# A change to a kernel

A Trainium2 kernel in raw Bass. Each change is traced through the code before it is run; then its result is given, and at the end why.

## The inputs

From the reference program:

~~~python
D_MODEL = 2048
BATCH = 1
SEQ = 256
DEPTH = 1
DEC_BATCH = 8
DEC_SEQ = 8
PAST_LEN = 2048
PAGE_SIZE = 128
N_META = 16
MIX_WIDTH = D_MODEL
GLA_WIDTH = MIX_WIDTH // 2
GLA_HEADS = 4
GLA_DV = GLA_WIDTH // GLA_HEADS
GLA_DK = GLA_DV // 2
GLA_KEY_WIDTH = GLA_HEADS * GLA_DK
GLA_RANK = 16
GLA_GATE_NORM = 16.0
GLA_CHUNK = 64
S5_WIDTH = MIX_WIDTH - GLA_WIDTH
S5_GROUP = 16
S5_GROUPS = S5_WIDTH // S5_GROUP
S5_STATE = 64
N_GROUPS = 4
EXPERTS_PER_GROUP = 8
N_EXPERTS = N_GROUPS * EXPERTS_PER_GROUP
EXPERT_HIDDEN = D_MODEL // 4
TOP_K = 2
EXPERT_BLOCK = 128
EPS = 1e-6
IN_COLS = 2 * GLA_KEY_WIDTH + 2 * GLA_WIDTH + GLA_RANK + S5_WIDTH
kernel_name = 'hymba_gla_s5_hmoe_step'
~~~

The reference program's inputs, by name, type and shape:

~~~text
x_prompt: float32 [1, 256, 2048]
x_sample: float32 [8, 8, 2048]
state_gla: float32 [1, 8, 4, 128, 256]
state_s5_re: float32 [1, 8, 64, 64]
state_s5_im: float32 [1, 8, 64, 64]
meta: float32 [16, 2048]
g_mix: float32 [1, 2048]
w_in: float32 [1, 2048, 4112]
w_gk2: float32 [1, 16, 512]
b_gk: float32 [1, 512]
g_gla: float32 [1, 4, 256]
lam_re: float32 [1, 64, 64]
lam_im: float32 [1, 64, 64]
log_dt: float32 [1, 64]
s5_b_re: float32 [1, 64, 64, 16]
s5_b_im: float32 [1, 64, 64, 16]
s5_c_re: float32 [1, 64, 16, 64]
s5_c_im: float32 [1, 64, 16, 64]
d_skip: float32 [1, 64, 16]
w_glu: float32 [1, 1024, 1024]
b_glu: float32 [1, 1024]
w_out: float32 [1, 2048, 2048]
g_ffn: float32 [1, 2048]
w_rg: float32 [1, 2048, 4]
b_rg: float32 [1, 4]
w_re: float32 [1, 4, 2048, 8]
b_re: float32 [1, 4, 8]
w_gate: float32 [1, 32, 2048, 512]
w_up: float32 [1, 32, 2048, 512]
w_down: float32 [1, 32, 512, 2048]
g_final: float32 [2048]
~~~

## The kernel

This version passes the check below. Parts that the changes do not touch are left out, as marked.

~~~python
import math
from contextlib import ExitStack
import concourse.bass as bass
from concourse import mybir
F32 = mybir.dt.float32
I32 = mybir.dt.int32
U32 = mybir.dt.uint32
BF16 = mybir.dt.bfloat16
ALU = mybir.AluOpType
ACT = mybir.ActivationFunctionType
AX = mybir.AxisListType
D = 2048
# ... lines 13 to 17 left out
TO = SEQ + NS
XT_ROWS = T // 3
XW = 256
H, DK, DV = 4, 128, 256
# ... lines 22 to 24 left out
LC = 4
NCK, NPC, NCO, MC = T // LC, NPRE // LC, TO // LC, N_META // LC
NB = NJ // 4
CL = 32
NCP = (NPRE + CL - 1) // CL
PADT = NCP * CL - NPRE
NCS = NS // CL
NCH = NCP + NCS
SPC = CL // DSEQ
NG, EPG, NE, HID = 4, 8, 32, 512
CAP = 32
EPR = 4
SLOTS = EPR * CAP
NA = 2 * TO
NOVF = (NA - 1) // (CAP + 1)
NROUND = NE // EPR
# ... lines 41 to 43 left out
EPS = 1e-6
# ... lines 45 to 50 left out
NO_ROW = 4096
ARENA = 53188
TILES = ([("u", c) for c in range(8)] + [("a", 0)] + [("q", h) for h in range(4)] + [("k", h) for h in range(4)]
         + [("v", m) for m in range(8)] + [("r", m) for m in range(2)] + [("gk", h) for h in range(4)]
         + [("r", m) for m in range(2, 8)] + [("glu", c) for c in range(8)])
TIDX = {t: i for i, t in enumerate(TILES)}
# ... lines 57 to 74 left out
    def sync(self):
        if self.n:
            self.eng.wait_ge(self.sem, self.n)
class Region:
    def __init__(self, arena, start, size):
        self.arena, self.at, self.end = arena, start, start + size
# ... lines 81 to 94 left out
def build(nc, A):
    ctx = ExitStack()
    with ctx:
        def sem(name):
            return ctx.enter_context(nc.semaphore(name))
        arena = ctx.enter_context(nc.sbuf_tensor("arena", [128, ARENA], F32))
        ps = ctx.enter_context(nc.psum_tensor("ps", [128, 8, 512], F32))
        SIZE_A, SIZE_B, SIZE_C, SIZE_D = 24576, 8192, 5120, 12288
# ... lines 103 to 122 left out
        rT = ra.take(8, TO)
# ... lines 124 to 141 left out
        o_all = Region(arena, at_u, 2688).take(NCH - 1, DV)
# ... lines 143 to 146 left out
        Psel = r.take(3, SLOTS)
# ... lines 148 to 151 left out
        fold, slotL = r.take(128), r.take(128)
# ... lines 153 to 156 left out
        xcol, wrow, wq, rowf, rowc = r.take(1), r.take(1), r.take(1), r.take(1), r.take(1)
# ... lines 158 to 162 left out
        GUs = r.take(HID)
        Hs = r.take(4, CAP)
        HT = r.take(4, CAP)
# ... lines 166 to 168 left out
        mixT = Region(arena, at_c, SIZE_C).take(16, TO)
# ... lines 170 to 173 left out
        row_scale, tok = r.take(128), r.take(3, 2)
# ... lines 175 to 196 left out
        S = r.take(H, DV)
# ... lines 198 to 218 left out
        ident = r.take(128)
# ... lines 220 to 254 left out
        ssum = r.take(16)
# ... lines 256 to 331 left out
        st_added = sem("st_added")
        o_sqrt = sem("o_sqrt")
        o_rstd = sem("o_rstd")
        o_scaled = sem("o_scaled")
        o_turned = sem("o_turned")
        mix_gla = sem("mix_gla")
# ... lines 338 to 360 left out
        weights_used = sem("weights_used")
# ... lines 362 to 368 left out
        gu_copied = sem("gu_copied")
        gu_turned = sem("gu_turned")
        silu_ready = sem("silu_ready")
        hid_ready = sem("hid_ready")
# ... lines 373 to 378 left out
        last_added = sem("last_added")
# ... lines 380 to 382 left out
        fin_ss = [sem(f"fin_ss{t}") for t in range(3)]
        fin_rstd = [sem(f"fin_rstd{t}") for t in range(3)]
# ... lines 385 to 388 left out
        wq_ready = sem("wq_ready")
        rowf_ready = sem("rowf_ready")
# ... lines 391 to 398 left out
        XB = (2, 3, 5, 6)
        OB = ((0, 1, 4), (5, 6, 4))
        FB = (5, 7)
        TR = [128, 128, 64]
# ... lines 403 to 408 left out
        def st_count(c):
            return 2 * min(c, NCP) + 2 * SPC * max(c - NCP, 0)
# ... lines 411 to 415 left out
        def gate_up(i):
            return ps[:, 1, 256 * (i % 2):256 * (i % 2) + 256].rearrange("p (k x t) -> p k x t", k=4, x=2)
# ... lines 418 to 421 left out
        def _(sp):
# ... lines 423 to 426 left out
            def load_chunk(n):
                kind, i = CHUNKS[n]
                if n >= 2:
# ... lines 430 to 432 left out
                    else:
                        sp.wait_ge(proj_done, TIDX[(k0, 2 * i0 + 1)] + 1)
                if kind == "glu":
                    src, dst = w_glu[:, :, 256 * i:256 * i + 256], ring[n % 2][:, 0:2048]
                elif kind == "out":
                    src, dst = w_out[:, :, 256 * i:256 * i + 256], ring[n % 2]
                else:
                    c0 = COL0[kind] + 256 * i
                    src, dst = w_in[:, :, c0:c0 + 256], ring[n % 2]
# ... lines 442 to 446 left out
                sp.dma_start(dst.rearrange("p (k n) -> p k n", n=256), src).then_inc(ring_loaded[n % 2], 16)
# ... lines 448 to 479 left out
            for n in range(2, CIDX[("out", 2)]):
# ... lines 481 to 486 left out
                if n == CIDX[("glu", 2)]:
                    sp.wait_ge(proj_done, TIDX[("glu", 0)])
# ... lines 489 to 491 left out
            def expert_weights(e, first, pieces, fine=False):
                step = 1 if fine else 2
                for j in pieces[::step]:
                    if j < 8:
                        name, at = ("w_gate", "w_up")[j // 2 % 2], 2 * (j // 4) + j % 2
                        src, used = A[name][0].rearrange("e (p k) n -> e p (k n)", k=KT), 4 * (j // 4) + 2 * (j % 2) + 2
                    else:
                        src, at, used = A["w_down"][0].rearrange("e (p k) n -> e p (k n)", k=4), j - 8, j + 1
                    if not fine:
                        used += 2 if j < 8 else 1
                    if first is not None:
                        sp.wait_ge(weights_used, 12 * first + (used - 12))
# ... lines 504 to 506 left out
            sp.wait_ge(st_added, 2 * st_count(NCH))
# ... lines 508 to 511 left out
            def store_rows(c):
                cols = slice(256 * c, 256 * c + 256)
                sp.wait_ge(h_added, 3 * c + 2)
                sp.dma_start(hn_rows[0:SEQ, cols].rearrange("(t p) d -> p t d", p=128), hrow[:, 0:2, cols]).then_inc(hn_stored, 16)
                sp.wait_ge(h_added, 3 * c + 3)
                sp.dma_start(hn_rows[SEQ:TO, cols], hrow[0:NS, 2, cols]).then_inc(hn_stored, 16)
            for i in range(2, 8):
                load_chunk(CIDX[("out", i)])
                if i == 2:
                    sp.wait_ge(mix_gla, 2 * (NCH - 1))
# ... lines 522 to 570 left out
            for t in range(3):
                sp.wait_ge(fin_ready, t + 1)
                sp.dma_start(outs[t], hn[0:TR[t], t, :]).then_inc(y_stored, 16)
            sp.wait_ge(y_scattered, 32)
        @block.gpsimd
        def _(pool):
# ... lines 577 to 585 left out
            keep(ident, [[1, 128]], 0, -1).then_inc(ident_made, 1)
# ... lines 587 to 698 left out
            def cols(tab, a, b):
# ... lines 700 to 752 left out
            for r_, name in enumerate(("re", "im")):
                pool.dma_start(A[f"new_s5_{name}_prompt"].rearrange("l b (j g) p -> (l b j) (g p)", g=2),
                               hlT[0:NJ, 3 * r_, :]).then_inc(stores, 16)
                dst = A[f"new_s5_{name}_sample"].rearrange("l b (j g) p -> (l b j) (g p)", g=2)
                for m in range(2):
                    pool.dma_start(dst[128 * m:128 * m + 128, :], hlT[:, 3 * r_ + 1 + m, :]).then_inc(stores, 16)
            pool.wait_ge(st_added, 2 * st_count(NCH))
# ... lines 760 to 812 left out
            for x in range(4):
                pool.dma_start(gfinX[CAP * x:CAP * x + CAP], A["g_final"][512 * x:512 * x + 512]
                               .rearrange("(a d) -> a d", a=1).broadcast_to([CAP, 512])).then_inc(gains_loaded, 16)
# ... lines 816 to 841 left out
        def _(act):
# ... lines 843 to 849 left out
            def load_table(func):
                st.sync()
                st(sc.activation(warm, ident[0:1, 0:1], func))
# ... lines 853 to 865 left out
            def root(t):
                act.wait_ge(xn_rstd, 2 * t + 1)
                sc.activation(xss[0:XT_ROWS, t:t + 1], xss[0:XT_ROWS, t:t + 1], ACT.Sqrt).then_inc(xn_sqrt, 1)
# ... lines 869 to 916 left out
            def read_y(c):
                act.wait_ge(h_used, c + 1)
                for q in range(4):
                    for i in range(LC):
                        at = zT[32 * q:32 * q + 32, c, i:TO:LC]
                        y = sc.activation(at, ps[32 * i:32 * i + 32, YB[c % 2], NCO * q:NCO * q + NCO], ACT.Copy)
                y.then_inc(y_read, 1)
            def evacuate(p):
# ... lines 925 to 937 left out
                elif kind in "qkv":
# ... lines 939 to 944 left out
                    if kind == "v":
                        h_, dst = i // 2, vT[:, i % 2].rearrange("p c (h i) -> p c h i", i=CL)
                    else:
                        h_, dst = i, kT
# ... lines 949 to 958 left out
                elif kind == "r":
                    sc.activation(rT[:, i, :], src[:, 0:TO], ACT.Silu).then_inc(proj_read, 1)
# ... lines 961 to 964 left out
            def gates():
                act.wait_ge(rotated, 2 * NB)
                act.wait_ge(proj_read, TIDX[("gk", 3)] + 1)
# ... lines 968 to 981 left out
            def copy_v(c):
                act.wait_ge(front_done, c + 1)
                if c >= 2:
                    act.wait_ge(st_done, st_count(c - 1))
                sc.activation(Vn[c % 2], ps[:, 4, 0:DV], ACT.Copy).then_inc(v_copied, 1)
            def read_o(c):
                if c >= 1:
                    act.wait_ge(o_done, c)
                    st(sc.activation(junk, ps[:, 6, 0:DV], ACT.Square, accum_out=gss[:, c - 1:c]))
                    sc.activation(o_all[:, c - 1, :], ps[:, 6, 0:DV], ACT.Copy).then_inc(o_read, 1)
            def scale_o(chunks):
                for c in chunks:
                    sc.activation(o_all[:, c, :], o_all[:, c, :], ACT.Copy, scale=gss[:, 16 + c:17 + c]).then_inc(o_scaled, 1)
            for p in range(len(TILES)):
# ... lines 996 to 1018 left out
                if TILES[p] == ("glu", 5):
                    act.wait_ge(o_sqrt, 1)
                    sc.activation(gss[:, 0:NCH - 1], gss[:, 0:NCH - 1], ACT.Sqrt).then_inc(o_sqrt, 1)
# ... lines 1022 to 1037 left out
            for i in range(8):
                for t in range(3):
# ... lines 1040 to 1042 left out
                    sc.activation(hjunk[0:TR[t]], hrow[0:TR[t], t, 256 * i:256 * i + 256], ACT.Square,
                                  accum_out=ssp[0:TR[t], t, i:i + 1]).then_inc(h_ss, 1)
# ... lines 1045 to 1050 left out
            sc.activation(hss[:, 0:3], hss[:, 0:3], ACT.Sqrt).then_inc(h_rstd, 1)
# ... lines 1052 to 1055 left out
            for i in range(2):
                act.wait_ge(ex_in, i + 1)
                x_ = (x4.rearrange("p t g -> p (t g)"), x1.rearrange("p t g -> p (t g)"))[i]
                sc.activation(x_, x_, ACT.Exp).then_inc(ex_out, 1)
            def expert(m, i, inputs, last=False, ending=False):
                n = EPR * m + i
                if isinstance(n, int) and n == 0:
                    act.wait_ge(small_done, 1)
                act.wait_ge(gu_turned, n + 1)
                sc.activation(Hs, gate_up(i)[:, :, 0, :], ACT.Silu).then_inc(silu_ready, 1)
                if last:
                    return
                first = isinstance(m, int) and m == 0
                if first and i == 0:
                    return
                act.wait_ge(weights_used, 12 * (n + 1))
                if ending:
                    sc.activation(Os3[0:64], ps[0:64, 6, :], ACT.Copy).then_inc(out_a, 2)
                    return
                if not first:
                    act.wait_ge(sc_done, 6 * m)
                for i_ in (0, 1) if first and i == 1 else (i,):
                    for x in range(2):
                        sc.activation(Os[CAP * i_:CAP * i_ + CAP, 512 * x:512 * x + 512],
                                      ps[CAP * x:CAP * x + CAP, 6 + i_ % 2, :], ACT.Copy).then_inc(out_a, 1)
# ... lines 1081 to 1090 left out
            expert(0, 2, None)
            expert(0, 3, 1)
            n_over = act.value_load(novf[0:1, 0:1], min_val=0, max_val=NOP)
            with act.Fori(1, NROUND - 1) as m:
                expert(m, 0, None)
                expert(m, 1, None)
                expert(m, 2, None)
                expert(m, 3, m + 1)
            with act.If(n_over > 0):
                with act.Fori(0, NOP) as o:
                    expert(o + (NROUND - 1), 0, o + (NROUND - 1))
                    for i in range(1, EPR):
                        expert(o + (NROUND - 1), i, None)
                act.nop()
            def token_root(t):
                act.wait_ge(last_added, 2 * (t + 1))
                sc.activation(hn[0:TR[t], t, :], hrow[0:TR[t], t, :], ACT.Square, accum_out=ssum[0:TR[t], 8 + t:9 + t])\
                  .then_inc(fin_rstd[t], 1)
                act.wait_ge(fin_ss[t], 1)
                sc.activation(ssum[0:TR[t], 8 + t:9 + t], ssum[0:TR[t], 8 + t:9 + t], ACT.Sqrt).then_inc(fin_rstd[t], 1)
            m_last = n_over + (NROUND - 1)
            expert(m_last, 0, m_last)
            copy_gains((0, 1, 2, 3))
            expert(m_last, 1, None)
            expert(m_last, 2, None, False, True)
            load_table(ACT.Sqrt)
# ... lines 1117 to 1126 stand in the diff
            act.wait_ge(yq_root, 1)
            sc.activation(ssq[:, 1:2], ssq[:, 1:2], ACT.Sqrt).then_inc(yq_root, 1)
        @block.vector
        def _(dve):
            ve = nc.vector
            st = Steps(dve, dve_steps)
            def mean(t):
                v = xss[0:XT_ROWS, t:t + 1]
                dve.wait_ge(xn_sq, t + 1)
                ve.tensor_scalar(v, v, 1.0 / D, EPS, ALU.mult, ALU.add).then_inc(xn_rstd, 1)
# ... lines 1137 to 1139 left out
            def part(n):
                t, g = n // 4, n % 4
                dve.wait_ge(xn_turned, n + 1)
                ve.tensor_tensor(xnT[:, 4 * g:4 * g + 4, XT_ROWS * t:XT_ROWS * t + XT_ROWS],
                                 ps[:, XB[n % 4], 0:4 * XT_ROWS].rearrange("p (k t) -> p k t", k=4),
# ... lines 1145 to 1235 left out
            def kernel_blocks(c):
# ... lines 1237 to 1250 left out
                for i in range(1, 3):
                    for i_ in range(i):
                        at = 32 * (3 - i + i_)
# ... lines 1254 to 1324 left out
            dve.wait_ge(proj_read, TIDX[("gk", 3)] + 1)
# ... lines 1326 to 1352 left out
            ve.tensor_tensor(bp, bc(lastp, 2, CL), bp, ALU.subtract).then_inc(gate_b, 1)
# ... lines 1354 to 1359 left out
            def front(c):
# ... lines 1361 to 1365 left out
                if c >= 1:
                    dve.wait_ge(st_done, st_count(c))
# ... lines 1368 to 1379 left out
            def add_states(c, which=None):
                sample = c >= NCP
                for s_ in which or range(SPC if sample else 1):
                    dve.wait_ge(st_done, st_count(c) + (4 * (s_ // 2) + 3 + s_ % 2 if sample else 2))
                    for h_ in range(H):
                        b_, at = state_bank(c, s_, h_)
                        if sample:
                            dst = sstate[c - NCP][:, s_, h_]
                            dcol = eb[:, c, h_, DSEQ * s_ + DSEQ - 1:DSEQ * s_ + DSEQ]
                        else:
                            dst, dcol = S[:, h_], eb[:, c, h_, CL - 1:CL]
                        if c == 0 and h_ == 0:
                            dve.wait_ge(masks_made, 3)
                        if h_ == 0 and c >= 1:
                            dve.wait_ge(st_added, 2 * st_count(c))
                        ve.scalar_tensor_tensor(out=dst, in0=dst, scalar=dcol, in1=ps[:, b_, at:at + DV], op0=ALU.mult,
                                                op1=ALU.add).then_inc(st_added, 1)
            def gate_s5(c):
                dve.wait_ge(proj_read, TIDX[("glu", c)] + 1)
                dve.wait_ge(z_ready, 1)
                ve.tensor_tensor(mixT[:, 8 + c, :], glu_t[c % 2], zT[:, c, :], ALU.mult).then_inc(mix_s5, 1)
            for c in range(NCH - 1):
# ... lines 1402 to 1404 left out
                if kind == "glu":
                    gate_s5(i)
                    m = slice(2 * i, 2 * i + 2)
                    st(ve.tensor_tensor(rT[:, m], rT[:, m], bc(ggla[:, m].unsqueeze(2), 2, TO), ALU.mult))
            front(NCH - 1)
            add_states(NCH - 1, range(2))
            dve.wait_ge(o_read, NCH - 1)
            g10 = gss[:, 0:NCH - 1]
            ve.tensor_scalar(g10, g10, 1.0 / DV, EPS, ALU.mult, ALU.add).then_inc(o_sqrt, 1)
            gate_s5(4)
# ... lines 1415 to 1430 stand in the diff
                    dve.wait_ge(wout_done, 3 * i + t + 1)
                    if t < 2:
                        d_ = hrow[:, t, 256 * i:256 * i + 256]
                        ve.tensor_tensor(d_, d_, ps[:, OB[i % 2][t], 0:256], ALU.add).then_inc(h_added, 1)
                    else:
# ... lines 1436 to 1442 left out
            for t in range(3):
                st(ve.tensor_reduce(hss[0:TR[t], t:t + 1], ssp[0:TR[t], t, :], AX.X, ALU.add))
            st.sync()
            ve.tensor_scalar(hss[:, 0:3], hss[:, 0:3], 1.0 / D, EPS, ALU.mult, ALU.add).then_inc(h_rstd, 1)
# ... lines 1447 to 1449 left out
            ve.reciprocal(tok[:, :, 1], hss[:, 0:3]).then_inc(h_rstd, 1)
# ... lines 1451 to 1523 left out
            ve.tensor_scalar(rowid, ps[:, 1, 0:1], -1.0, float(NO_ROW), ALU.mult, ALU.add).then_inc(row_known, 1)
# ... lines 1525 to 1562 left out
            def spread_copies():
                for i, dst in enumerate((slotB, ewtB)):
                    dve.wait_ge(spread_done, i + 1)
                    ve.tensor_copy(dst, ps[:, 4 + 2 * i:6 + 2 * i, 0:TO]).then_inc(spread_copied, 1)
            def way_back(m, column=slotp):
# ... lines 1568 to 1572 left out
                else:
                    dve.wait_ge(whalf, m)
                    ve.tensor_scalar(slotp, slotp, float(SLOTS), None, ALU.add).then_inc(wstep, 1)
# ... lines 1576 to 1582 left out
            def add_part(m, i, last=False):
                t, j = i // 2, i % 2
                b_ = 4 - 2 * j
                dve.wait_ge(sc_done, 6 * m + i + (7 if last else 1))
                d_ = hrow[0:TR[t], t, 1024 * j:1024 * j + 1024]
                ve.tensor_tensor(d_, d_, ps[0:TR[t], b_:b_ + 2, :].rearrange("p b c -> p (b c)"), ALU.add)\
                    .then_inc(last_added if last else sc_added, 1)
            def expert(m, i, inputs, ahead=None, sel=None, column=slotp, ending=False):
                n, first = EPR * m + i, isinstance(m, int) and m == 0
# ... lines 1592 to 1596 left out
                if back:
                    if ahead is not None:
                        name_row(ahead)
                    add_part(m - 1, 0)
                    add_part(m - 1, 1)
                if ending:
                    for x in range(4):
# ... lines 1604 to 1612 stand in the diff
                    add_part(m - 1, 2)
                    add_part(m - 1, 3)
                if i and inputs is not None:
                    x_parts(inputs)
                dve.wait_ge(silu_ready, n + 1)
                ve.tensor_tensor(HT, Hs, gate_up(i)[:, :, 1, :], ALU.mult)\
                    .then_inc(hid_ready, 1)
# ... lines 1620 to 1625 stand in the diff
                    way_back(m, column)
                elif sel is not None and not start:
                    select(sel)
                if start:
                    return
# ... lines 1631 to 1636 stand in the diff
                for i_ in (0, 1) if late else (i,):
                    for x in range(2, 4):
                        ve.tensor_copy(Os[CAP * i_:CAP * i_ + CAP, 512 * x:512 * x + 512],
                                       ps[CAP * x:CAP * x + CAP, 6 + i_ % 2, :]).then_inc(out_b, 1)
                if late:
# ... lines 1642 to 1644 left out
            def name_row(m):
                dve.wait_ge(rows_named, m + 1)
                ve.tensor_scalar(row_scale, ident, ps[:, 3, 1:2], None, ALU.mult)
                ve.tensor_scalar(rowid, ps[:, 3, 0:1], -1.0, float(NO_ROW), ALU.mult, ALU.add).then_inc(row_known, 1)
# ... lines 1649 to 1651 left out
            def x_parts(m, to=xT):
# ... lines 1653 to 1657 left out
                for i in range(4):
# ... lines 1659 to 1661 left out
                    ve.tensor_tensor(to[:, 4 * i:4 * i + 4], ps[:, 2 + i % 2, :].rearrange("p (k t) -> p k t", k=4),
                                     bc(gT[:, 4 * i:4 * i + 4].unsqueeze(2), 2, SLOTS), ALU.mult)\
                      .then_inc((xT_a, xT_b)[i % 2], 1)
            def select(m):
                dve.wait_ge(p_ready, 3 * m)
                ve.tensor_scalar(slot, slot, float(SLOTS), None, ALU.add).then_inc(p_step, 1)
                dve.wait_ge(p_step, m)
                for t in range(3):
                    ve.tensor_scalar(Psel[:, t], slot, destf[:, t, 0:1], None, ALU.is_equal).then_inc(p_half, 1)
                dve.wait_ge(p_half, 3 * m + 3)
                for t in range(3):
                    ve.scalar_tensor_tensor(out=Psel[:, t], in0=slot, scalar=destf[:, t, 1:2], in1=Psel[:, t],
                                            op0=ALU.is_equal, op1=ALU.add).then_inc(p_ready, 1)
            expert(0, 0, 0, None, 1)
            expert(0, 1, None, 1)
            expert(0, 2, None)
            expert(0, 3, 1, None, 2)
            dve.wait_ge(hn_ready, 3)
            n_over = dve.value_load(novf[0:1, 0:1], min_val=0, max_val=NOP)
            with dve.Fori(1, NROUND - 1) as m:
                expert(m, 0, None, m + 1)
                expert(m, 1, None)
                expert(m, 2, None)
                expert(m, 3, m + 1, None, m + 2)
            dve.wait_ge(whalf, NROUND - 1)
            st(ve.tensor_scalar(slotp, slotp, float(SLOTS), None, ALU.add))
            st.sync()
            with dve.If(n_over > 0):
                with dve.Fori(0, NOP) as o:
                    expert(o + (NROUND - 1), 0, o + NROUND, None, o + (NROUND + 1))
# ... lines 1692 to 1702 stand in the diff
                ve.scalar_tensor_tensor(out=hn[rr, t, :], in0=hrow[rr, t, :], scalar=ssum[rr, 12 + t:13 + t],
                                        in1=gfin[rr], op0=ALU.mult, op1=ALU.mult).then_inc(fin_ready, 1)
            m_last = n_over + (NROUND - 1)
            dve.wait_ge(rconst, 2)
            expert(m_last, 0, None, None, None, slotq)
            dve.wait_ge(wsel_ready, m_last + 1)
            ve.tensor_reduce(wrow, Wsel, AX.X, ALU.add).then_inc(wrow_ready, 1)
            ve.scalar_tensor_tensor(out=Wh, in0=slotB, scalar=slot3, in1=ewtB, op0=ALU.is_equal, op1=ALU.mult)\
                .then_inc(whalf, 1)
            dve.wait_ge(whalf, m_last + 2)
            ve.tensor_tensor(Wsel3, Wh[:, 0], Wh[:, 1], ALU.add).then_inc(wsel_ready, 1)
            expert(m_last, 1, None)
            dve.wait_ge(p_ready, 3 * (m_last + 2))
            for t in range(3):
                ve.tensor_scalar(Psel[:, t], slotL, destf[:, t, 0:1], None, ALU.is_equal).then_inc(p_half, 1)
            dve.wait_ge(p_half, 3 * (m_last + 3))
            for t in range(3):
                ve.scalar_tensor_tensor(out=Psel[:, t], in0=slotL, scalar=destf[:, t, 1:2], in1=Psel[:, t],
                                        op0=ALU.is_equal, op1=ALU.add).then_inc(p_ready, 1)
            expert(m_last, 2, None, None, None, slotp, True)
            n = EPR * m_last + (EPR - 1)
# ... lines 1724 to 1734 stand in the diff
            ve.tensor_copy(row_p, rowf).then_inc(rows_ready, 1)
            ve.tensor_scalar(rowc, rowf, 4.0 * SEQ, 4.0 * NO_ROW, ALU.is_lt, ALU.mult).then_inc(rowf_ready, 1)
            dve.wait_ge(rowf_ready, 3)
# ... lines 1738 to 1749 stand in the diff
            ve.scalar_tensor_tensor(out=yq, in0=ps[:, 7, :], scalar=wq, in1=hsel, op0=ALU.mult, op1=ALU.add)\
                .then_inc(yq_ready, 1)
            dve.wait_ge(yq_folded, 1)
            ve.tensor_scalar(ssq[:, 1:2], ps[:, 1, 2:3], 1.0 / D, EPS, ALU.mult, ALU.add).then_inc(yq_root, 1)
            dve.wait_ge(yq_root, 2)
# ... lines 1755 to 1761 left out
        def _(pe):
# ... lines 1763 to 1765 left out
            for r_ in range(2):
                te.transpose(ps[:, 4, NJ * r_:NJ * r_ + NJ], lam_ld[:, r_, :], ident[0:NJ, 0:NJ])
            pe.wait_ge(ldt_spread, 1)
            te.transpose(ps[:, 4, 2 * NJ:3 * NJ], ldt_x.rearrange("j g p -> j (g p)"), ident[0:NJ, 0:NJ]).then_inc(prm_turned, 1)
            def repeat_turns(count):
                for k in range(count):
                    te.transpose(ps[:, 7, 0:XT_ROWS], xr[:, 1, k % KT:D:KT], ident[0:XT_ROWS, 0:XT_ROWS])
# ... lines 1773 to 1822 left out
            def s5_in(c):
# ... lines 1824 to 1826 left out
                te.transpose(ps[:, YB[c % 2], TO:TO + 128], KT_, ident).then_inc(pad_turned, 1)
# ... lines 1828 to 1850 left out
            def gla_front(c):
# ... lines 1852 to 1860 left out
                if c > NCP:
                    pe.wait_ge(st_added, 2 * st_count(c))
# ... lines 1863 to 1867 left out
            def gla_back(c):
# ... lines 1869 to 1873 left out
                if c >= 1:
                    pe.wait_ge(st_added, 2 * st_count(c))
# ... lines 1876 to 1879 left out
                if c:
                    te.matmul(ps[:, 6, 0:DV], PTm[c % 2], Vn[c % 2], start=True, stop=False, skip_group_check=True)
                    for s_ in range(SPC if sample else 1):
                        for h_ in range(H):
                            rows = slice(CL * h_, CL * h_ + CL)
                            lhs = qexp[:, h_, s_, :] if sample else qT[:, c, h_, :]
                            rhs = sstate[c - NCP][:, s_, h_] if sample else S[:, h_]
                            last = s_ == (SPC if sample else 1) - 1
                            mm = te.matmul(ps[rows, 6, 0:DV], lhs, rhs, start=False, stop=last, skip_group_check=True)
# ... lines 1889 to 1891 left out
                else:
                    pe.wait_ge(st_done, st_count(c) + 1)
                    states(c, 0, (2, 3)).then_inc(st_done, 1)
            def states(c, s_, heads):
                for h_ in heads:
                    rows = slice(CL * h_, CL * h_ + CL)
                    b_, at = state_bank(c, s_, h_)
                    mm = te.matmul(ps[:, b_, at:at + DV], Kexp[rows, s_, :], Vn[c % 2][rows], start=True, stop=True)
                return mm
            def sample_states(c, s_):
                if s_:
                    pe.wait_ge(st_added, 2 * st_count(c) + 2 * H)
                n = st_count(c) + 2 * s_
                states(c, s_, (0, 1)).then_inc(st_done, 1)
                states(c, s_ + 1, (0, 1)).then_inc(st_done, 1)
                pe.wait_ge(st_done, n + 1)
# ... lines 1908 to 1914 stand in the diff
                    if GLA_BACK[c] == h_:
                        gla_back(c)
                    if GLA_FRONT[c] == h_:
                        gla_front(c)
            for p, (kind, i) in enumerate(TILES):
# ... lines 1920 to 1926 left out
                n = CIDX[(kind, i // 2)] if kind in ("u", "q", "k", "v", "r", "glu") else None
                if n is not None and n >= 1 and i % 2 == 0:
                    pe.wait_ge(ring_loaded[n % 2], 16 * (n // 2 + 1))
                if kind == "glu" and i == 0:
# ... lines 1931 to 1933 left out
                kt = 8 if kind == "glu" else 1 if kind == "gk" else KT
                if kind == "gk":
                    pe.wait_ge(proj_read, TIDX[("a", 0)] + 1)
                for k in range(kt):
# ... lines 1938 to 1954 left out
                    else:
                        w = ring[n % 2][:, 0:256 * kt].rearrange("p (k n) -> p k n", n=256)[:, k, 128 * (i % 2):128 * (i % 2) + 128]
                        x = zT[:, k, :] if kind == "glu" else xnT[:, k, N_META:T] if kind in "qr" else xnT[:, k, :]
                        o = out if kind not in ("q", "r", "glu") else out[:, 0:TO]
                        mm = te.matmul(o, w, x, start=(k == 0), stop=(k == kt - 1))
                    if p == 0 and k % 4 == 3 and k < 15:
                        mm.then_inc(raw_read, 1)
# ... lines 1962 to 1976 stand in the diff
                te.transpose(ps[0:NJ, 2 + r_, 0:128], hl[:, r_, 0, :], ident)
                for m in range(2):
                    mm = te.transpose(ps[:, 2 + r_, 128 + 128 * m:256 + 128 * m],
                                      hl[:, r_, 1 + 4 * m:5 + 4 * m, :].rearrange("p s j -> p (s j)"), ident)
                mm.then_inc(hl_turned, 1)
            def turn_h(i):
# ... lines 1983 to 1987 left out
                for k in range(2):
                    for t in range(2):
                        te.transpose(ps[:, 2 + k, 128 * t:128 * t + 128],
                                     hrow[:, t, 256 * i + 128 * k:256 * i + 128 * k + 128], ident)
                pe.wait_ge(h_added, 3 * i + 3)
                for k in range(2):
                    te.transpose(ps[:, 2 + k, SEQ:TO], hrow[0:NS, 2, 256 * i + 128 * k:256 * i + 128 * k + 128],
                                 ident[0:NS, 0:NS]).then_inc(hn_turned, 1)
            def logits(i):
                pe.wait_ge(wr_ready, 2)
                pe.wait_ge(hnT_ready, 2 * i + 2)
                for k in range(2):
                    mm = te.matmul(ps[64 * k:64 * k + NL, 7, 0:TO], Wr[:, 2 * i + k, :], hT[i % 2][:, k, :],
# ... lines 2001 to 2007 stand in the diff
                w = ring[n % 2].rearrange("p (k n) -> p k n", n=256)
                for t in range(3):
                    if t == 2 and i:
# ... lines 2011 to 2024 stand in the diff
                    if i and t == 1:
                        logits(i - 1)
            def stay_busy(count, cols=512):
                for k in range(count):
                    te.matmul(ps[:, 5, 0:cols], ident, hrow[:, k % 2, 0:cols], start=True, stop=True)
# ... lines 2030 to 2034 left out
            for t in range(3):
                mm = te.transpose(ps[0:TR[t], 4, NL * t:NL * t + NL], logT[:, 0, 128 * t:128 * t + TR[t]], ident[0:NL, 0:NL])
# ... lines 2037 to 2039 left out
            for t in range(4):
                for t2 in range(min(t + 1, 3)):
                    mm = te.matmul(ps[:, 4, NE * t:NE * t + NE], (tri16 if t2 == t else ones16)[0:TR[t2]], M01[0:TR[t2], t2, :],
# ... lines 2043 to 2101 left out
            def add_back(m, i):
                t, j = i // 2, i % 2
                if i == 0:
                    pe.wait_ge(out_a, 2 * EPR * (m + 1))
                    pe.wait_ge(out_b, 2 * EPR * (m + 1))
# ... lines 2107 to 2113 left out
            def add_back_pair(m, i):
                t, j = i // 2, i % 2
                if i == 0:
                    pe.wait_ge(gfin_ready, 4)
                    pe.wait_ge(sc_added, 6 * m)
                    pe.wait_ge(out_a, 2 * EPR * m + 4)
                    pe.wait_ge(out_b, 2 * EPR * m + 4)
                    pe.wait_ge(wsel_ready, m + 1)
                elif t == 1:
                    pe.wait_ge(sc_added, 6 * m + i - 1)
                for x in range(2):
                    mm = te.matmul(ps[0:TR[t], 4 - 2 * j + x, :], Wsel[0:2 * CAP, 128 * t:128 * t + TR[t]],
                                   Os[0:2 * CAP, 1024 * j + 512 * x:1024 * j + 512 * x + 512], start=True, stop=True)
                mm.then_inc(sc_done, 1)
            def add_back_third(m, i):
                t, j = i // 2, i % 2
                if i == 0:
                    pe.wait_ge(out_a, 2 * EPR * m + 6)
                    pe.wait_ge(out_b, 2 * EPR * m + 6)
# ... lines 2133 to 2135 left out
                else:
                    pe.wait_ge(last_added, i - 1)
                for x in range(2):
                    g = slice(CAP * (2 * j + x), CAP * (2 * j + x) + CAP)
                    mm = te.matmul(ps[0:TR[t], 4 - 2 * j + x, :], Wsel3[g, 128 * t:128 * t + TR[t]], Os3[g, :],
                                   start=True, stop=True)
# ... lines 2142 to 2154 stand in the diff
                                       hrow[0:TR[t], t, 512 * x:512 * x + 512], start=(t == 0), stop=(t == 2))
                mm.then_inc(hsel_done, 1)
            def spread_gains(quarters):
                pe.wait_ge(gains_loaded, 7 * 16)
                for x in quarters:
                    if x >= 2:
                        pe.wait_ge(gfin_ready, x - 1)
                    te.matmul(ps[:, 2 + x % 2, :], ones[CAP * x:CAP * x + 1, :], gfinX[CAP * x:CAP * x + 1, :],
                              start=True, stop=True).then_inc(gains_spread, 1)
            def expert(m, i, inputs, ahead=None, turned=None, over=False, ending=False):
                n, first = EPR * m + i, isinstance(m, int) and m == 0
# ... lines 2166 to 2169 left out
                last = ending and i == EPR - 1
# ... lines 2171 to 2176 left out
                    pe.wait_ge(xT_a, 2 * rows + 2)
                    pe.wait_ge(xT_b, 2 * rows + 2)
                for q in range(4):
                    if start:
                        pe.wait_ge((xT_a, xT_b)[q % 2], q // 2 + 1)
# ... lines 2182 to 2189 stand in the diff
                    elif last or late or (first and i == 2 and q == 1):
                        loads = (3 if q == 1 else 2) if last else n
                        pe.wait_ge(piece_loaded[2 * q - 1], 16 * loads)
                        pe.wait_ge(piece_loaded[2 * q + 1], 16 * loads)
                    for k in range(2):
                        if ending and i == 2 and q == 3 and k == 1:
                            pe.wait_ge(sc_added, 6 * m + 4)
                        for x in range(4):
                            up, at = x // 2, 2 * k + x % 2
                            mm = te.matmul(ps[CAP * x:CAP * x + CAP, 0, :], xt[:, 4 * q + at, CAP * i:CAP * i + CAP],
                                           (next_first[up] if late and q == 0 else wpiece[4 * (q // 2) + 2 * up + q % 2])
                                           [:, HID * at:HID * at + HID],
                                           start=(q == 0 and k == 0), stop=(q == 3 and k == 1))
                        if k == 1:
                            mm.then_inc(weights_used, 2)
# ... lines 2205 to 2211 left out
                            pe.wait_ge(row_known, ahead + 1)
                        add_back(m - 1, 1)
                    if ending and i == 1 and q in (1, 2):
                        pe.wait_ge(sc_added, 6 * m)
                        spread_gains((2 * q - 2, 2 * q - 1))
# ... lines 2217 to 2225 stand in the diff
                elif i and inputs is not None:
                    turn_rows(inputs)
                pe.wait_ge(gu_copied, n + 1)
                if start:
                    pe.wait_ge(rconst, 2)
                for k in range(4):
                    at = 256 * (i % 2) + 2 * CAP * k
# ... lines 2233 to 2238 stand in the diff
                pe.wait_ge(hid_ready, n + 1)
                if first and i == 2:
                    pe.wait_ge(spread_copied, 2)
                if not first or i >= 2:
                    pe.wait_ge(out_a, 2 * (n - 1))
                    pe.wait_ge(out_b, 2 * (n - 1))
                for k in range(4):
                    if k % 2 == 0:
                        pe.wait_ge(piece_loaded[8 + k], 16 * (n + 1))
                    elif last or (late and k == 3):
                        pe.wait_ge(piece_loaded[8 + k], 32 if last and k == 3 else 16)
                    for x in range(4):
                        mm = te.matmul(ps[CAP * x:CAP * x + CAP, 6 + i % 2, :], HT[:, k, :],
# ... lines 2252 to 2257 stand in the diff
            expert(0, 0, 0)
            expert(0, 1, None, 1)
            expert(0, 2, None)
            expert(0, 3, 1)
            pe.wait_ge(small_done, 1)
            n_over = pe.value_load(novf[0:1, 0:1], min_val=0, max_val=NOP)
            with pe.Fori(1, NROUND - 1) as m:
                expert(m, 0, None, m + 1)
                expert(m, 1, None)
                expert(m, 2, None)
                expert(m, 3, m + 1)
            with pe.If(n_over > 0):
                with pe.Fori(0, NOP) as o:
                    for i in range(EPR):
                        expert(o + (NROUND - 1), i, None, None, o + NROUND, True)
                pe.nop()
            for i in range(EPR):
                expert(n_over + (NROUND - 1), i, None, None, NROUND - 1, False, True)
            pe.wait_ge(yq_ss, 1)
            te.matmul(ps[:, 1, 2:3], fold, ssq[:, 0:1], start=True, stop=True).then_inc(yq_folded, 1)
# ... lines 2278 to 2299 left out
~~~

## The check

Each version is built for the chip and then run in the instruction-level simulator with its race detector on. The run must end, and the outputs must be finite and agree with the reference within bounds. A version can fail by a data race, a semaphore race, a deadlock, NaN or inf, wrong values, a read of memory that it has not written, or a refusal by the build. The simulator fills memory that was never written with NaN and refuses most reads of bytes that still belong to an earlier tile.

## Change 1, to the kernel above

~~~diff
--- before.py
+++ after.py
@@ -1117,10 +1117,10 @@
             for t in range(3):
                 token_root(t)
             load_table(ACT.Silu)
+            expert(m_last, 3, None, True)
+            load_table(ACT.Sqrt)
             act.wait_ge(hsel_done, 1)
             sc.activation(hsel, ps[:, 6, :], ACT.Copy).then_inc(hsel_copied, 1)
-            expert(m_last, 3, None, True)
-            load_table(ACT.Sqrt)
             act.wait_ge(yq_ready, 1)
             act.wait_ge(sc_done, 6 * m_last + 12)
             sc.activation(Os[:, 0:512], yq, ACT.Square, accum_out=ssq[:, 0:1]).then_inc(yq_ss, 1)
@@ -1415,16 +1415,19 @@
             dve.wait_ge(o_sqrt, 2)
             ve.reciprocal(gss[:, 16:16 + NCH - 1], g10).then_inc(o_rstd, 1)
             add_states(NCH - 1, range(2, SPC))
-            for i in range(5, 8):
-                gate_s5(i)
-            st.sync()
-            for c in range(NCH - 1):
-                for hf in range(2):
-                    n = 2 * c + hf
-                    dve.wait_ge(o_turned, n + 1)
-                    dst = mixT[:, hf:8:2, CL * c:CL * c + CL]
-                    ve.tensor_tensor(dst, ps[:, XB[n % 4], 0:128].rearrange("p (h i) -> p h i", i=CL),
-                                     rT[:, hf:8:2, CL * c:CL * c + CL], ALU.mult).then_inc(mix_gla, 1)
+            def mix_o(chunks):
+                for c in chunks:
+                    at, cols = 256 * (c % 2), slice(CL * c, CL * c + CL)
+                    dve.wait_ge(o_turned, 10 if c == 4 else 4 * (c // 2) + 4)
+                    ve.tensor_tensor(mixT[:, 0:8, cols].rearrange("p (h f) i -> p f h i", f=2),
+                                     ps[:, 2 + c // 2, at:at + 256].rearrange("p (f h i) -> p f h i", f=2, i=CL),
+                                     rT[:, 0:8, cols].rearrange("p (h f) i -> p f h i", f=2), ALU.mult).then_inc(mix_gla, 2)
+            gate_s5(5)
+            gate_s5(6)
+            st.sync()
+            mix_o(range(5))
+            gate_s5(7)
+            mix_o(range(5, NCH - 1))
             dve.wait_ge(res_loaded, 48)
             for i in range(8):
                 for t in range(3):
@@ -1604,9 +1607,6 @@
                         add_part(m, x)
                 dve.wait_ge(weights_used, 12 * n + 8)
                 ve.tensor_copy(GUs, ps[:, 0, :]).then_inc(gu_copied, 1)
-                if ending:
-                    add_part(m, 4)
-                    add_part(m, 5)
                 if start:
                     select(sel)
                 if back:
@@ -1620,6 +1620,8 @@
                 if back:
                     add_part(m - 1, 4)
                     add_part(m - 1, 5)
+                if ending:
+                    add_part(m, 4)
                 if late:
                     to_diagonals()
                 elif back:
@@ -1631,6 +1633,7 @@
                 dve.wait_ge(weights_used, 12 * (n + 1))
                 if ending:
                     ve.tensor_copy(Os3[64:128], ps[64:128, 6, :]).then_inc(out_b, 2)
+                    add_part(m, 5)
                     return
                 if not first:
                     dve.wait_ge(sc_done, 6 * m)
@@ -1692,11 +1695,13 @@
                     for i in range(1, EPR):
                         expert(o + (NROUND - 1), i, None)
                 dve.nop()
+            def last_mean(t):
+                x_ = ssum[0:TR[t], 8 + t:9 + t]
+                dve.wait_ge(fin_rstd[t], 1)
+                ve.tensor_scalar(x_, x_, 1.0 / D, EPS, ALU.mult, ALU.add).then_inc(fin_ss[t], 1)
             def last_norm(t):
                 rr = slice(0, TR[t])
                 x_ = ssum[rr, 8 + t:9 + t]
-                dve.wait_ge(fin_rstd[t], 1)
-                ve.tensor_scalar(x_, x_, 1.0 / D, EPS, ALU.mult, ALU.add).then_inc(fin_ss[t], 1)
                 dve.wait_ge(fin_rstd[t], 2)
                 ve.reciprocal(ssum[rr, 12 + t:13 + t], x_).then_inc(fin_ss[t], 1)
                 dve.wait_ge(fin_ss[t], 2)
@@ -1724,11 +1729,20 @@
             for x in range(6):
                 add_part(m_last, x, True)
             dve.wait_ge(gfin_ready, 4)
+            last_mean(0)
             last_norm(0)
+            last_mean(1)
+            last_mean(2)
+            dve.wait_ge(weights_used, 12 * n + 8)
+            ve.tensor_copy(GUs, ps[:, 0, :]).then_inc(gu_copied, 1)
             last_norm(1)
+            dve.wait_ge(silu_ready, n + 1)
+            ve.tensor_tensor(HT, Hs, gate_up(EPR - 1)[:, :, 1, :], ALU.mult)\
+                .then_inc(hid_ready, 1)
+            last_norm(2)
             dve.wait_ge(rows_named, NROUND + 1)
-            ve.tensor_copy(wq, ps[:, 1, 1:2]).then_inc(wq_ready, 1)
-            ve.tensor_scalar(rowf, ps[:, 1, 0:1], -4.0, 4.0 * NO_ROW, ALU.mult, ALU.add).then_inc(rowf_ready, 1)
+            ve.tensor_copy(wq, ps[:, 3, 1:2]).then_inc(wq_ready, 1)
+            ve.tensor_scalar(rowf, ps[:, 3, 0:1], -4.0, 4.0 * NO_ROW, ALU.mult, ALU.add).then_inc(rowf_ready, 1)
             dve.wait_ge(rowf_ready, 1)
             ve.tensor_tensor(rowf, rowf, xcol, ALU.add).then_inc(rowf_ready, 1)
             dve.wait_ge(rowf_ready, 2)
@@ -1738,12 +1752,6 @@
             ve.tensor_tensor(rowc, rowc, rowf, ALU.add).then_inc(rowf_ready, 1)
             dve.wait_ge(rowf_ready, 4)
             ve.tensor_scalar(row_s, rowc, -4.0 * SEQ, None, ALU.add).then_inc(rows_ready, 1)
-            last_norm(2)
-            dve.wait_ge(weights_used, 12 * n + 8)
-            ve.tensor_copy(GUs, ps[:, 0, :]).then_inc(gu_copied, 1)
-            dve.wait_ge(silu_ready, n + 1)
-            ve.tensor_tensor(HT, Hs, gate_up(EPR - 1)[:, :, 1, :], ALU.mult)\
-                .then_inc(hid_ready, 1)
             dve.wait_ge(hsel_copied, 1)
             dve.wait_ge(wq_ready, 1)
             dve.wait_ge(weights_used, 12 * (n + 1))
@@ -1908,7 +1916,17 @@
                 states(c, s_, (2, 3)).then_inc(st_done, 1)
                 pe.wait_ge(st_done, n + 2)
                 states(c, s_ + 1, (2, 3)).then_inc(st_done, 1)
+            def turn_o(chunks):
+                for c in chunks:
+                    for hf in range(2):
+                        at = 256 * (c % 2) + 128 * hf
+                        te.transpose(ps[:, 2 + c // 2, at:at + 128], o_all[:, c, 128 * hf:128 * hf + 128], ident)\
+                          .then_inc(o_turned, 1)
             def gla_half(h_):
+                if h_ == 2 * TIDX[("glu", 7)] + 1:
+                    pe.wait_ge(st_added, 2 * st_count(NCH))
+                    pe.wait_ge(o_scaled, 5)
+                    turn_o(range(5))
                 for c in range(NCH):
                     if c >= NCP and GLA_BACK[c] + 1 == h_:
                         sample_states(c, 2)
@@ -1962,15 +1980,9 @@
                     if p == 0 and k == 3:
                         spread_rstd()
                 mm.then_inc(proj_done, 1)
-            pe.wait_ge(st_added, 2 * st_count(NCH))
-            for c in range(NCH - 1):
-                pe.wait_ge(o_scaled, c + 1)
-                for hf in range(2):
-                    n = 2 * c + hf
-                    if n >= 4:
-                        pe.wait_ge(mix_gla, n - 3)
-                    te.transpose(ps[:, XB[n % 4], 0:128], o_all[:, c, 128 * hf:128 * hf + 128], ident).then_inc(o_turned, 1)
-            pe.wait_ge(mix_gla, 2 * (NCH - 1) - 2)
+            pe.wait_ge(mix_gla, 10)
+            pe.wait_ge(o_scaled, NCH - 1)
+            turn_o(range(5, NCH - 1))
             pe.wait_ge(hl_saved, 2 * NB)
             pe.wait_ge(st_added, 2 * st_count(NCH))
             for r_ in range(2):
@@ -2001,7 +2013,6 @@
                                    start=(i == 0), stop=(i == 7), skip_group_check=True)
                 return mm
             pe.wait_ge(mix_s5, 8)
-            pe.wait_ge(mix_gla, 2 * (NCH - 1))
             for i in range(8):
                 n = CIDX[("out", i)]
                 pe.wait_ge(ring_loaded[n % 2], 16 * (n // 2 + 1))
@@ -2011,14 +2022,17 @@
                         pe.wait_ge(h_added, 3 * i)
                     elif i >= 2:
                         pe.wait_ge(h_added, 3 * (i - 2) + t + 1)
-                    for m in range(16):
+                    for k in range(16):
+                        m = (8 + k) % 16
+                        if i == 0 and t == 0 and m == 0:
+                            pe.wait_ge(mix_gla, 2 * (NCH - 1))
                         if t < 2:
                             mm = te.matmul(ps[:, OB[i % 2][t], 0:256], mixT[:, m, 128 * t:128 * t + 128], w[:, m, :],
-                                           start=(m == 0), stop=(m == 15))
+                                           start=(k == 0), stop=(k == 15))
                         else:
                             for x in range(2):
                                 mm = te.matmul(ps[NS * x:NS * x + NS, OB[i % 2][t], 0:128], mixT[:, m, SEQ:TO],
-                                               w[:, m, 128 * x:128 * x + 128], start=(m == 0), stop=(m == 15))
+                                               w[:, m, 128 * x:128 * x + 128], start=(k == 0), stop=(k == 15))
                     mm.then_inc(wout_done, 1)
                     if i and t == 0:
                         turn_h(i - 1)
@@ -2142,13 +2156,13 @@
                 mm.then_inc(sc_done, 1)
             def take_rows(m):
                 pe.wait_ge(p_ready, 3 * (m + 3))
+                pe.wait_ge(last_added, 6)
                 for t in range(3):
-                    te.matmul(ps[:, 1, 0:1], Psel[0:TR[t], t, :], tok[0:TR[t], t, 0:1], start=(t == 0), stop=(t == 2))
+                    te.matmul(ps[:, 3, 0:1], Psel[0:TR[t], t, :], tok[0:TR[t], t, 0:1], start=(t == 0), stop=(t == 2))
                 pe.wait_ge(wrow_ready, 1)
                 pe.wait_ge(rconst, 2)
-                te.matmul(ps[:, 1, 1:2], fold[SLOTS - CAP:SLOTS, :], wrow[SLOTS - CAP:SLOTS], start=True, stop=True)\
+                te.matmul(ps[:, 3, 1:2], fold[SLOTS - CAP:SLOTS, :], wrow[SLOTS - CAP:SLOTS], start=True, stop=True)\
                   .then_inc(rows_named, 1)
-                pe.wait_ge(last_added, 6)
                 for t in range(3):
                     for x in range(4):
                         mm = te.matmul(ps[CAP * x:CAP * x + CAP, 6, :], Psel[0:TR[t], t, CAP * x:CAP * x + CAP],
@@ -2182,8 +2196,6 @@
                     if last and q < 3:
                         add_back_third(m, 2 * q)
                         add_back_third(m, 2 * q + 1)
-                    if last and q == 2:
-                        take_rows(m)
                     if q % 2 == 0:
                         pe.wait_ge(piece_loaded[2 * q], 16 * (n + 1))
                         pe.wait_ge(piece_loaded[2 * q + 2], 16 * (n + 1))
@@ -2217,9 +2229,6 @@
                     if ending and i == 2 and q == 1:
                         for x in range(4):
                             add_back_pair(m, x)
-                    if ending and i == 2 and q == 3:
-                        add_back_pair(m, 4)
-                        add_back_pair(m, 5)
                 if back:
                     add_back(m - 1, 2)
                     add_back(m - 1, 3)
@@ -2233,6 +2242,10 @@
                     mm = te.matmul(ps[:, 1, at:at + 2 * CAP], GUs[:, k:HID:4], fold2.rearrange("p x t -> p (x t)"),
                                    start=True, stop=True)
                 mm.then_inc(gu_turned, 1)
+                if last:
+                    take_rows(m)
+                if ending and i == 2:
+                    add_back_pair(m, 4)
                 if back:
                     add_back(m - 1, 4)
                     add_back(m - 1, 5)
@@ -2252,6 +2265,8 @@
                                        (next_down[k] if late else wpiece[8 + k])[:, 512 * x:512 * x + 512],
                                        start=(k == 0), stop=(k == 3))
                     mm.then_inc(weights_used, 1)
+                if ending and i == 2:
+                    add_back_pair(m, 5)
                 if late:
                     spread()
                     name_rows(ahead)
~~~

### Trace

1. The diff in order.
- ACT tail: `expert(m_last, 3, None, True)` and the Sqrt table load move ahead of the `hsel` copy (bank 6).
- DVE: `mix_o` replaces the per-half multiply. It touches banks 2 to 6, `mixT[:, 0:8]`, `o_turned`, and `mix_gla` by 2. `gate_s5(7)` moves between its two calls.
- DVE expert: `add_part(m, 4)` moves after `HT`, and `add_part(m, 5)` after the `Os3` copy.
- DVE tail: `last_mean` is split out, the last `GUs` and `HT` move up, and `wq` and `rowf` read bank 3 instead of bank 1.
- PE: `turn_o` is added, first inside `gla_half`, then after the tiles.
- PE output projection: K order becomes 8..15, 0..7, with the `mix_gla` wait at m == 0.
- PE: `take_rows` uses bank 3 and is called after `gu_turned`.
- PE: `add_back_pair` 4 and 5 move later.

2. Sizes. XT_ROWS*3 = T and TO = SEQ + NS, with SEQ = 256 and NS = 64, give TO = 320 and T = 336. NPRE = 272, so NCP = 9, NCS = 2, NCH = 11, and ten chunks 0..9 are turned.

3. `turn_o` against `mix_o`. Each chunk gives two `o_turned` increments, so the count after chunk c is 2(c+1).
- DVE waits 4 for c = 0 and 1, 8 for c = 2 and 3, and `10 if c == 4`. For c = 5 it is 12, for c = 6 and 7 it is 16, for c = 8 and 9 it is 20.
- Each wait covers every transpose going to the bank being read: bank 2 gets chunks 0 and 1, bank 3 gets 2 and 3, bank 5 gets 6 and 7, bank 6 gets 8 and 9.
- Bank 4 is split: chunk 4 in columns 0 to 255, chunk 5 in 256 to 511. Can PE write chunk 5 while DVE reads chunk 4? `pe.wait_ge(mix_gla, 10)` needs five increments of 2, so chunk 4 has been read.
- No wait is short.

4. Layout. The transpose of `o_all[:, c, 128*hf:...]` puts columns (h i) at `at + 128*hf`, which matches `"p (f h i) -> p f h i"`. The old destination `hf:8:2` is index 2h + hf, and `(h f)` gives the same index. The operands have three free dimensions and only one tensor input is in PSUM, as the Trainium skill's PSUM page requires of a VectorE instruction. `rT` scaling precedes `st.sync()`. The values agree.

5. Deadlock in the glu phase? At half 2*TIDX[glu,7]+1 PE waits for `st_added` at its total and `o_scaled` 5.
- DVE reaches `add_states(NCH - 1, range(2, SPC))` after `o_sqrt` 2, which ACT gives at tile glu 5. `o_read` 10 before it means that `gla_back(10)` was issued earlier.
- DVE then runs `gate_s5(5)` and `gate_s5(6)`, needing only tiles 5 and 6 read, and only then waits for `o_turned`. `gate_s5(7)` follows `mix_o(range(5))`, whose transposes PE issues before finishing tile 7.
- Where ACT calls `scale_o` is left out, and so are the GLA_BACK values. The printed lines show no cycle.

6. Banks during tile 7. The transposes use banks 2, 3 and 4 while the tile's accumulation is open.
- The old code wrote banks 2 and 3 right after the last tile without waiting for its evacuation, so those two do not hold the tile.
- Bank 4 held V (`ps[:, 4, 0:DV]`), read by ACT before the last `o_read`. The full `st_added` and `o_scaled` waits come later than that.
- The tile's `out` bank is left out.
- `mixT[:, 0:8]` is now written before tile 7 ends. Tile 7 reads `zT` and the ring. The placement of `zT` is left out, so nothing printed shows an overlap with region C.

7. After the tiles. The `hl` transposes use banks 2 and 3. Their DVE readers are chunks 0 to 3, finished at `mix_gla` 10. The removed wait for 18 protected the old rotation, whose readers of banks 2 and 3 were still pending. Closed by `pe.wait_ge(mix_gla, 10)`.

8. Output projection. k = 0..7 gives m = 8..15, covered by `mix_s5` 8. m = 0 occurs at k = 8 of i = 0, t = 0, behind the wait for 20, which ten increments of 2 reach. Bank 0 is the only output before that wait. Bank 4 (t = 2) and banks 5 and 6 (i = 1) come later, after every `mix_o` read. Start and stop follow k, so the `first_mm` behaviour of the PSUM page is respected. SP's wait for 2*(NCH-1) is also met by the total.

9. Pairs 4 and 5. `add_back_pair` has no wait of its own for t = 2. The retained `pe.wait_ge(sc_added, 6 * m + 4)` at q = 3, k = 1 precedes both, so banks 4/5 and 2/3 have been read.
- DVE waits `sc_done` 6m+5 for part 4 after giving `hid_ready`. PE gives it before waiting for `hid_ready`, so there is no cycle.
- Part 5 waits for 6m+6, which PE gives after its down projection, without needing `out_b`.
- DVE's `ending` is true only for i = 2, so each part is added once.

10. Does `add_back_third` still wait for part 5? Formerly `out_b` followed parts 4 and 5 on DVE. Now `out_b` precedes part 5, so `out_b` at 2*EPR*m+6 no longer implies that banks 2/3 are free. The second third writes them. Lines 2133 to 2135 are left out, and a wait on `sc_added` there would decide it. The sibling `add_back_pair` waits on `sc_added` in its own i == 0 branch. This is the thinnest spot, and it stays open on the print.
- Pair 5 reads `Os[0:64]` while ACT may write `Os3`. Where `Os3` lies is left out.

11. DVE tail against ACT. ACT runs `token_root(0)`, (1), (2), each needing `fin_ss[t]` 1. DVE gives mean 0, waits for root 0, then gives means 1 and 2. Mean 2 waits for Square 2, which ACT reaches after root 1, already enabled. `last_norm` still waits `fin_rstd` 2 and `fin_ss` 2. Each t uses its own column and semaphores.

12. Last expert. PE gives `weights_used` 12n+8, DVE copies `GUs`, PE gives `gu_turned`. ACT Silu gives `silu_ready`, DVE writes `HT`, PE continues. `take_rows` sits between `gu_turned` and the `hid_ready` wait and needs `p_ready`, `last_added` 6 and `wrow_ready`, all given earlier on DVE. `rows_named` is awaited only after `HT`. ACT waits for `hsel_done` after Silu. No cycle. The old `GUs` reads complete first, since the PE page says that MATMULs complete in program order.

13. Bank 3 in `take_rows`. Thirds write banks 2 to 5 and DVE reads them. `last_added` 6 now stands before the first matmul, so all reads are over. The column 1 matmul starts after column 0's group has ended. Bank 1 is left to Silu, `HT` and the late `yq_folded`. Bank 6's former contents were read before `out_a` and `out_b` 2*EPR*m+6, which the first third awaits.

14. Tables. Silu is loaded before the Silu call, Sqrt afterwards and before the final root. Copy and Square fit either: the ScalarE page says cheap functions are in every set.

15. Weighing. The counts of the new GLA turn close at 10 and 20, and the tail has no cycle. The riskiest accesses are the second third's write of banks 2/3, resting on left-out lines, and the early `turn_o`, whose bank 4 reuse closes with `mix_gla` 10. If a fault exists, a PSUM race at the thirds is likeliest, with a stall at `o_scaled` next. The printed lines show no failure, so the forecast is a pass.

Verdict before the run: it passes the check (chance of passing: 77 in 100).

### Result

The version passed the check.

## Why change 1 passed

A near version failed with a data race:

~~~text
PsumBankConflict: PSUM bank conflict (core 0): Activation READ(ps) and the earlier PE WRITE(ps) both use PSUM bank 1, partitions 0-31, and nothing orders them: the earlier instruction is PE instruction #3729 and engine Activation is only synchronized with PE instructions through #3727.
Prior Instruction I-7327 :  PE Matmult out=[dt.float32@ps_set+512:[[4096, 128], [1, 1]]] in=[dt.float32@arena_set+37186:[[53188, 128], [1, 1]], dt.float32@arena_set+24704:[[53188, 128], [1, 128]]] start_tensor_calc=False stop_tensor_calc=False tile_size=(128, 128) tile_position=(0, 0) 
[cut]
~~~

From that version to this one:

~~~diff
--- before.py
+++ after.py
@@ -1742,6 +1742,6 @@
             last_norm(2)
             dve.wait_ge(rows_named, NROUND + 1)
-            ve.tensor_copy(wq, ps[:, 1, 1:2]).then_inc(wq_ready, 1)
-            ve.tensor_scalar(rowf, ps[:, 1, 0:1], -4.0, 4.0 * NO_ROW, ALU.mult, ALU.add).then_inc(rowf_ready, 1)
+            ve.tensor_copy(wq, ps[:, 3, 1:2]).then_inc(wq_ready, 1)
+            ve.tensor_scalar(rowf, ps[:, 3, 0:1], -4.0, 4.0 * NO_ROW, ALU.mult, ALU.add).then_inc(rowf_ready, 1)
             dve.wait_ge(rowf_ready, 1)
             ve.tensor_tensor(rowf, rowf, xcol, ALU.add).then_inc(rowf_ready, 1)
@@ -2157,11 +2157,11 @@
             def take_rows(m):
                 pe.wait_ge(p_ready, 3 * (m + 3))
+                pe.wait_ge(last_added, 6)
                 for t in range(3):
-                    te.matmul(ps[:, 1, 0:1], Psel[0:TR[t], t, :], tok[0:TR[t], t, 0:1], start=(t == 0), stop=(t == 2))
+                    te.matmul(ps[:, 3, 0:1], Psel[0:TR[t], t, :], tok[0:TR[t], t, 0:1], start=(t == 0), stop=(t == 2))
                 pe.wait_ge(wrow_ready, 1)
                 pe.wait_ge(rconst, 2)
-                te.matmul(ps[:, 1, 1:2], fold[SLOTS - CAP:SLOTS, :], wrow[SLOTS - CAP:SLOTS], start=True, stop=True)\
+                te.matmul(ps[:, 3, 1:2], fold[SLOTS - CAP:SLOTS, :], wrow[SLOTS - CAP:SLOTS], start=True, stop=True)\
                   .then_inc(rows_named, 1)
-                pe.wait_ge(last_added, 6)
                 for t in range(3):
                     for x in range(4):
~~~

The easiest break was in `take_rows`. This change moves it from before the last `gu_turned` to after it. `gu_turned` releases ACT's Silu, which reads `gate_up(i)[:, :, 0, :]`, and Silu in turn releases DVE's `HT` multiply. Both read bank 1.

The near version kept the `take_rows` outputs at `ps[:, 1, 0:1]` and `ps[:, 1, 1:2]`. Its run stopped on an Activation READ against a PE WRITE in bank 1, partitions 0-31. ACT was synchronized only through PE #3727, and the write was #3729. The one-column output at +512 with start and stop both False is likely the t = 1 matmul of that group. The Activation instruction is cut, so it is likely the Silu.

Here those outputs sit at `ps[:, 3, 0:1]` and `ps[:, 3, 1:2]`. The thirds also write bank 3 and DVE's `add_part` reads it, so `pe.wait_ge(last_added, 6)` now stands before the first matmul. All six reads are then over. DVE reads the new columns after `rows_named`.

Before the change, bank 1 was safe because `take_rows` preceded the `gu_turned` increment in PE order. The rule comes from the message and the PSUM page: two engines on one bank and quadrant need an order, even at different columns.

On a chip. No chip run of this version is shown, and a pass in the simulator leaves that open.

The trace in hindsight. The forecast was right. Step 13 decided it: `last_added` 6 before the first bank 3 write, bank 1 left to Silu and `HT`. It did not spell out that the moved call would race Silu in bank 1, and step 15 ranked other accesses as riskiest.

The counts of the GLA turn are right. Step 14 overreaches: "Copy and Square fit either" is credited to the page, whose list of fillers names relu, copy, identity and abs, not Square.

Step 6 guesses that banks 2 and 3 "do not hold the tile": the old code waited on `o_scaled`, whose place among ACT's evacuations is left out. Steps 5 and 10 rest on left-out lines. For the simulator, the pass settles the stall in 5, the tile bank in 6 and the thirds in 10.

To carry over. When PE writes are moved past the increment that releases another engine's PSUM read, compare banks rather than columns. If they are given a new bank, check that a wait covers that bank's last readers before the first write.
